# A change to a kernel

A Trainium2 kernel in raw Bass. Each change is traced through the code before it is run; then its result is given, and at the end why.

## The inputs

From the reference program:

~~~python
D_MODEL = 1024
BATCH = 1
SEQ = 512
DEPTH = 1
CHUNK = 64
Q_BLOCK = 128
PLE_DIM = 256
D_MIX = D_MODEL
D_ATTN = D_MIX // 2
D_CONV = D_MIX - D_ATTN
N_HEADS_A = 4
HEAD_DIM_V = D_ATTN // N_HEADS_A
HEAD_DIM_QK = HEAD_DIM_V // 2
CONV_WIDTH = 3
N_IN_PARTS = 8
D_IN = 4 * D_ATTN + 4 * D_CONV
EPS = 1e-6
SUBLN_EPS = 1e-5
DEPTH_2 = 2
N_MIXERS = 2
FOURIER_GROUPS = 4
FOURIER_GROUP_DIM = D_MODEL // FOURIER_GROUPS
RET_HEADS = 4
RET_QK_DIM = D_MODEL // RET_HEADS
RET_V_DIM = 2 * RET_QK_DIM
RET_CHUNK = 128
ROPE_BASE = 10000.0
D_FF = -(-8 * D_MODEL // (3 * 256)) * 256
_drawn_inputs = setup_inputs
def setup_inputs(seed=0):
    out = dict(first_inputs(seed))
    for name, value in second_inputs(seed + 1).items():
        if name != "x":
            out[name + "_2"] = value
    return out
def setup_inputs(seed=0):
    import zlib
    import numpy as np
    out = dict(_drawn_inputs(seed))
    spreads = {}
    factors = {'lambda_k1': 4.164,
     'lambda_q2': 4.39,
     'subln_gain': 6.354,
     'post_norm_gain': 4.275,
     'ple_norm_gain': 7.597,
     'b_ada_2': 5.312,
     'norm_mix_g_2': 44.333,
     'norm_ffn_g_2': 8.0,
     'final_norm_g_2': 8.049,
     'b_ada_final_2': 4.289}
    for name, (base, spread) in spreads.items():
        noise = np.random.default_rng([zlib.crc32(name.encode()), seed]).standard_normal(out[name].shape)
        drawn = base * np.exp(spread * noise) if base else spread * noise
        out[name] = __import__('jax').numpy.asarray(drawn.astype(out[name].dtype))
    for name, factor in factors.items():
        out[name] = (out[name] * factor).astype(out[name].dtype)
    return out
~~~

## The kernel

This version passes the check below. Parts that the changes do not touch are left out, as marked.

~~~python
import concourse.bass as bass
from concourse import mybir
from contextlib import ExitStack
P = 128
S = 512
D = 1024
KD = D // P
NH = 4
FF = 2816
FT = FF // P
NF = S // 2 + 2
HALF = (12, FT - 12)
# ... lines 13 to 33 left out
def gemm_order(K, M, ks=None, first_outer=True):
# ... lines 35 to 43 left out
CH = {}
# ... lines 45 to 52 left out
TI = {}
# ... lines 54 to 60 left out
BANK, TURN = [], []
# ... lines 62 to 65 left out
    BANK[_t] = (0, 1, 2, 5, 6, 3, 4)[(_t - TI["out"]) % 7]
# ... lines 67 to 71 left out
    BANK[_t] = (_t - TI["ret"]) % 7
# ... lines 73 to 95 left out
def build(nc, W, ADA, XT, PT, COLS, DIST, ROPE, DECAY, OUT):
# ... lines 97 to 99 left out
    with ctx:
        def sb(name, shape, dt=fp32):
            return ctx.enter_context(nc.sbuf_tensor(name, shape, dt))
        def sem(name):
            return ctx.enter_context(nc.semaphore(name))
# ... lines 105 to 112 left out
        b_hi = sb("b_hi", [P, 12, S], f32r)
        b_lo = sb("b_lo", [P, 12, S], f32r)
# ... lines 115 to 121 left out
        small = sb("small", [P, 72])
# ... lines 123 to 127 left out
        scr = sb("scr", [P, 9216])
        banks = ctx.enter_context(nc.psum_tensor("banks", [P, 8, 512], fp32))
        aux = banks[:, 7, :]
        early_cols = slice(0, COL["b_ada"])
        other_cols = slice(COL["b_ada"], NCOL)
        ident = cols[:, COL["ident"]:COL["ident"] + P]
# ... lines 134 to 140 stand in the diff
        ctanh = small[:, 32:40]
        gple = small[:, 40:48]
        vsum, vmean = small[:, 51:55], small[:, 55:59]
        ada_col = small[:, 64:72]
        but0, minus_but0, flip = (small[:, n:n + 1] for n in (48, 49, 50))
# ... lines 146 to 152 stand in the diff
        G = scr[:, 13 * S:14 * S + 2]
        lamt = scr[:, 15 * S:15 * S + 256]
        MIX, E = area(0, 8), area(8, 8)
        PV = scr[:, 16 * S:18 * S]
        XH, XL = b_hi, b_lo
        RPRE, RPRE2 = area(16), area(17)
# ... lines 159 to 161 left out
        T2 = area(0, 2)
        SG = area(2, 2)
        HD = area(4, 2)
        TURNED = scr[:, 6 * S:8 * S]
        FM = area(0, 4)
        FU = area(4, 4)
        GG, Y = area(0, 4), area(4, 4)
        COS, SIN = area(8), area(9)
        DEC = scr[:, 10 * S:10 * S + 896]
        RT = area(12, 4)
        VR = area(16, 2)
        raw_in = [sem(f"raw_in{s}") for s in range(RING)]
        whi = sem("whi")
        wlo = sem("wlo")
        w_used = sem("w_used")
        ada_in = [sem(f"ada_in{s}") for s in range(ADA_RING)]
        ada_sum, ada_folded = sem("ada_sum"), sem("ada_folded")
        ada_moved, ada_made = sem("ada_moved"), sem("ada_made")
        x_in = [sem(f"x_in{m}") for m in range(KD)]
        first_in, first_hi, rest_in, start_hi = sem("first_in"), sem("first_hi"), sem("rest_in"), sem("start_hi")
        cols_in, p_in, dist_in, rope_in, dec_in = (
            sem(n) for n in ("cols_in", "p_in", "dist_in", "rope_in", "dec_in"))
        const = sem("const")
        link_s = sem("dve_link")
        tile_ready, raw_ready, z_ready = sem("tile_ready"), sem("raw_ready"), sem("z_ready")
        pre_sum = sem("pre_sum")
        bank_read = [sem(f"bank_read{b}") for b in range(7)]
        aux_ready, aux_free = sem("aux_ready"), sem("aux_free")
        sq_ready, sq_added, r_ready = sem("sq_ready"), sem("sq_added"), sem("r_ready")
# ... lines 191 to 196 stand in the diff
        v_hi, wt_hi, pv_ready, o_copied, o_sq, o_r, o_out, mix_hi, mix_ready = (
            sem(n) for n in ("v_hi", "wt_hi", "pv_ready", "o_copied", "o_sq", "o_r", "o_out", "mix_hi",
                             "mix_ready"))
        zc_t, cv_out = sem("zc_t"), sem("cv_out")
        y_sum, y_rest, sum_hi, sum_lo = (sem(n) for n in ("y_sum", "y_rest", "sum_hi", "sum_lo"))
        p_hi, p_ready = sem("p_hi"), sem("p_ready")
        x_new, xg_hi, xg_ready, e_ready = (sem(n) for n in ("x_new", "xg_hi", "xg_ready", "e_ready"))
        gt_s, xh, xl, shift_hi, shift_ready = (
            sem(n) for n in ("gt_s", "xh", "xl", "shift_hi", "shift_ready"))
        z_hi, f_edge, f_low, f_sum, f_hi, f_ready = (
            sem(n) for n in ("z_hi", "f_edge", "f_low", "f_sum", "f_hi", "f_ready"))
        half_ready, half_read, half_sq, half_sum, half_stats, half_ln, half_r = (
            sem(n) for n in ("half_ready", "half_read", "half_sq", "half_sum", "half_stats", "half_ln", "half_r"))
        half_h, half_hi, half_a, half_scaled, half_done, fin = (
            sem(n) for n in ("half_h", "half_hi", "half_a", "half_scaled", "half_done", "fin"))
        hid_t, hid_hi, hid_ready = (sem(n) for n in ("hid_t", "hid_hi", "hid_ready"))
        x_scaled, x_done = sem("x_scaled"), sem("x_done")
        rot, rot_hi, rot_ready, v_mean, vv_hi, v_ready, gg_t, pd, pd_hi, y_sq, y_qs, y_r, y_f, y_hi, y_ready = (
            sem(n) for n in ("rot", "rot_hi", "rot_ready", "v_mean", "vv_hi", "v_ready", "gg_t", "pd", "pd_hi",
                             "y_sq", "y_qs", "y_r", "y_f", "y_hi", "y_ready"))
        out_done, e_ln = sem("out_done"), sem("e_ln")
        block = ctx.enter_context(nc.Block())
        def key_rows(buf):
            return buf[:, 9:12, :].rearrange("p k s -> p (k s)")
        def query_block(buf, b):
            rows = key_rows(buf).rearrange("p (s q) -> p s q", q=3 * P)
# ... lines 223 to 228 stand in the diff
        def added(v):
            return (0, 6, 13)[v]
        FRONT, BACK = slice(0, HT), slice(HT, S)
        front_tile = {4: TI["fout"] + 1, 6: TI["retout"], 7: TI["down1b"] + 2}
        def front_of(v, m):
# ... lines 234 to 241 left out
        def wait_raw(eng, at, t):
            eng.wait_ge(raw_ready, at("tile", t + 1))
        def read_out(ins, t):
            ins.then_inc(bank_read[BANK[t]], 1)
        def wait_read(eng, at, t):
            eng.wait_ge(bank_read[BANK[t]], at("bank", TURN[t] + 1))
        flat = At()
        @block.sync
        def _(sp):
# ... lines 251 to 255 left out
            def load_ada(at, a, first=False):
                if not first:
                    sp.wait_ge(ada_sum, at("ada", a - ADA_RING + 1))
# ... lines 259 to 315 left out
        def _(pool):
            def lo_part(at, c, first=False):
                pool.wait_ge(whi, at("chunk", c + 1))
                for q in range(QUARTERS):
                    part = slice(q * QW, (q + 1) * QW)
                    pool.tensor_tensor(w_lo[:, c % RING, part], w_raw[:, c % RING, part],
                                       w_hi[:, c % RING, part].bitcast(fp32), ALU.subtract).then_inc(wlo, 1)
            for c in range(2):
                for q in range(QUARTERS):
# ... lines 325 to 327 left out
                    pool.tensor_tensor(w_lo[:, c, part], w_raw[:, c, part], w_hi[:, c, part].bitcast(fp32),
                                       ALU.subtract).then_inc(wlo, 1)
# ... lines 330 to 339 left out
        def _(act):
            act.dma_start(cols[:, early_cols], COLS[:, early_cols]).then_inc(cols_in, 16)
            def split_w(at, c, first=False, free=False):
                if c >= N_CHUNK:
                    return
                act.wait_ge(raw_in[c % RING], at("slot", 16 * (c // RING + 1)))
                if not first and not free:
                    act.wait_ge(w_used, at("chunk", c - RING + 1))
                act.activation(w_hi[:, c % RING, :], w_raw[:, c % RING, :], ACT.Copy).then_inc(whi, 1)
# ... lines 349 to 353 left out
            def rsqrt(u, n, eps, done, at=flat):
                act.preload_act_table_set("natural_log_exp_and_others")
                act.wait_ge(aux_ready, at("aux", u + 1))
                act.activation(rinv[:, :], aux, ACT.Ln, bias=eps, scale=1.0 / n).then_inc(aux_free, 1)
                act.wait_ge(aux_free, at("aux", u + 1))
                act.activation(rinv[:, :], rinv[:, :], ACT.Exp, scale=-0.5).then_inc(done, 1)
# ... lines 360 to 369 left out
            def front_rsqrt(v):
                act.wait_ge(half_stats, v - 3)
                act.activation(rinv[:, FRONT], aux[:, FRONT], ACT.Ln, bias=eps6, scale=1.0 / D).then_inc(half_ln, 1)
                act.wait_ge(half_ln, v - 3)
                act.activation(rinv[:, FRONT], rinv[:, FRONT], ACT.Exp, scale=-0.5).then_inc(half_r, 1)
            def back_rsqrt(u):
                act.wait_ge(aux_ready, u + 1)
                act.activation(rinv[:, BACK], aux[:, BACK], ACT.Ln, bias=eps6, scale=1.0 / D).then_inc(aux_free, 1)
                act.wait_ge(aux_free, u + 1)
                act.activation(rinv[:, BACK], rinv[:, BACK], ACT.Exp, scale=-0.5).then_inc(r_ready, 1)
            def split_norm(v, a, u, t0, shift, c):
                def hi(m, part):
                    act.activation(a_hi[:, m, part], normed_of(m, part), ACT.Identity,
                                   bias=shift(m)).then_inc(half_hi if part is FRONT else h_hi, 1)
# ... lines 384 to 415 left out
            def halves(c):
                if c:
                    act.activation(w_hi[:, c, 0:HT * 2], w_raw[:, c, 0:HT * 2], ACT.Copy).then_inc(first_hi, 1)
                act.wait_ge(raw_in[c], 16)
                act.activation(w_hi[:, c, HT * 2:], w_raw[:, c, HT * 2:], ACT.Copy).then_inc(whi, 1)
            for m in range(KD):
                act.wait_ge(x_in[m], 16)
                act.activation(a_hi[:, m, :], X[:, m, :], ACT.Identity, bias=zero,
# ... lines 424 to 429 left out
                if m == 5:
                    split_w(flat, 2, True)
# ... lines 432 to 435 left out
                if m == 5:
                    act.wait_ge(lam_in, 1)
                    act.activation(lamv, lamp, ACT.Exp).then_inc(lam_e, 1)
                if m == 5:
                    act.dma_start(dist, DIST).then_inc(dist_in, 16)
            split_w(flat, 3, True)
            act.wait_ge(aux_ready, AUX["pre"] + 1)
            act.activation(RPRE, aux, ACT.Ln, bias=eps6, scale=1.0 / D).then_inc(aux_free, 1)
            act.wait_ge(aux_free, AUX["pre"] + 1)
            act.activation(RPRE, RPRE, ACT.Exp, scale=-0.5).then_inc(r_ready, 1)
            act.activation(ctanh, col("c", 0, KD), ACT.Tanh, scale=0.5).then_inc(lam_e, 1)
            t0, c0 = TI["body"], CH["body"]
            def exps(at, b):
# ... lines 449 to 456 stand in the diff
                src = aux[:, 0:min(n, 3 * P)].rearrange("p (s q) -> p s q", q=P)
                ins = act.activation(query_block(b_hi, b), src, ACT.Copy)
                if b == 3:
                    ins = act.activation(key_rows(b_hi)[:, key_row(3)], aux[:, 3 * P:S], ACT.Copy)
# ... lines 461 to 475 stand in the diff
                split_w(at, c0 + 9)
                weights_hi(at, 1)
                exps(at, 3)
                split_w(at, c0 + 10)
                weights_hi(at, 2)
                weights_hi(at, 3)
                act.wait_ge(z_ready, at("two", 2))
                act.activation(tmp[:, 1, :], banks[:, 3, :], ACT.Tanh, scale=0.5).then_inc(zc_t, 1)
                act.wait_ge(pv_ready, at("one", 1))
                act.activation(sq[:, 0, :], banks[:, 4, :], ACT.Copy).then_inc(o_copied, 1)
                act.activation(sqsum[:, :], banks[:, 4, :], ACT.Square).then_inc(o_sq, 1)
                act.wait_ge(o_sq, at("one", 1))
                act.activation(b_hi[:, 8, :], sqsum[:, :], ACT.Copy).then_inc(o_sum_hi, 1)
                act.wait_ge(cv_out, at("one", 1))
                act.activation(b_hi[:, bass.ds(i + 4, 1), :].rearrange("p a s -> p (a s)"), tmp[:, 0, :], ACT.Copy,
                               scale=0.5).then_inc(mix_hi, 1)
                split_w(at, c0 + 11)
                rsqrt(AUX["body"] + 5, P, eps5, o_r, at)
                act.wait_ge(o_out, at("one", 1))
                act.activation(b_hi[:, bass.ds(i, 1), :].rearrange("p a s -> p (a s)"), tmp[:, 0, :],
                               ACT.Copy).then_inc(mix_hi, 1)
            act.dma_start(PV, PT).then_inc(p_in, 16)
            c0, t0 = CH["out"], TI["out"]
            for n in range(8):
                if n != 3:
                    split_w(flat, c0 + n + 4)
                if n == 2:
                    act.wait_ge(p_in, 16)
                    act.activation(b_hi[:, 8:10, :].rearrange("p k s -> p (k s)"), PV, ACT.Copy).then_inc(p_hi, 1)
# ... lines 505 to 514 left out
            def x_high(m):
                act.wait_ge(x_new, m + 1)
                act.activation(a_hi[:, m, :], X[:, m, :], ACT.Copy).then_inc(xg_hi, 1)
# ... lines 518 to 532 left out
            c0, t0 = CH["gate"], TI["gate"]
            def sum_high():
                act.wait_ge(sq_added, added(2) + 7)
                act.activation(b_hi[:, 10, :], sqsum[:, :], ACT.Copy).then_inc(sum_hi, 1)
# ... lines 537 to 544 left out
            def gate_tile(m):
                wait_tile(act, flat, t0 + m)
                bank = banks[:, BANK[t0 + m], :]
                act.activation(bank, bank, ACT.Tanh, scale=0.5).then_inc(gt_s, 1)
# ... lines 549 to 558 left out
            for n in range(8):
# ... lines 560 to 563 left out
                if n == 1:
                    act.activation(shift_hl[:, :, 0], mod[:, 0:KD], ACT.Copy, scale=float(S)).then_inc(shift_hi, 1)
                    act.preload_act_table_set("natural_log_exp_and_others")
                    act.wait_ge(aux_ready, AUX["ple"] + 1)
                    act.activation(rinv[:, :], aux, ACT.Ln, bias=eps6, scale=1.0 / D).then_inc(e_ln, 1)
                    act.wait_ge(e_ln, 1)
                    act.activation(aux, rinv[:, :], ACT.Exp, scale=-0.5).then_inc(r_ready, 1)
# ... lines 571 to 584 left out
            act.activation(rcol[:, :], aux[:, 0:TB], ACT.Ln, bias=eps6, scale=1.0 / D).then_inc(aux_free, 1)
            act.wait_ge(aux_free, AUX["four"] + 1)
            act.activation(rcol[:, :], rcol[:, :], ACT.Exp, scale=-0.5).then_inc(r_ready, 1)
            act.wait_ge(r_ready, NORMS["four"] + 1)
            c0, t1 = CH["dft1"], TI["dft1"]
# ... lines 590 to 599 left out
            c0, t0 = CH["dft2"], TI["dft2"]
            def sine_rows(g):
# ... lines 602 to 611 left out
                act.activation(FU[0:1, 2 * (g % 2) + 1, 0:NF], edge, ACT.Copy).then_inc(f_edge, 1)
            def fourier_hi(g):
                for n in range(2):
                    act.wait_ge(f_sum, 2 * g + n + 1)
                    act.activation(b_hi[:, 2 * g + n, :], FM[:, 2 * (g % 2) + n, :], ACT.Copy).then_inc(f_hi, 1)
# ... lines 617 to 627 left out
            c0, t0 = CH["fout"], TI["fout"]
# ... lines 629 to 641 left out
            def up_body(at, c, t, j, g=None):
                for n in range(2):
# ... lines 644 to 654 left out
                    act.activation(dst, HD[:, n, :], ACT.Copy, scale=0.5).then_inc(hid_hi, 1)
# ... lines 656 to 697 left out
            def keys_queries(at, c, t):
# ... lines 699 to 704 left out
                for n in range(4):
                    act.wait_ge(rot, at("four", n + 1))
                    act.activation(b_hi[:, n, :], RT[:, 1 + 2 * (n % 2), :], ACT.Copy).then_inc(rot_hi, 1)
            def head(at, c, t):
                for n in range(3):
                    split_w(at, c + n + 4)
                for n in range(5):
                    if n < 4:
# ... lines 713 to 715 left out
                        read_out(act.activation(VR[:, n % 2, :], banks[:, BANK[t + n], :], ACT.Copy,
                                                accum_out=vsum[:, n:n + 1]), t + n)
                    if n:
                        act.wait_ge(v_mean, at("four", n))
                        act.activation(b_hi[:, 3 + n, :], VR[:, (n - 1) % 2, :], ACT.Identity,
                                       bias=vmean[:, n - 1:n]).then_inc(vv_hi, 1)
# ... lines 722 to 727 left out
                for n in range(4):
                    act.wait_ge(pd, at("four", n + 1))
                    act.activation(b_hi[:, 8 + n, :], tmp[:, n % 2, :], ACT.Copy).then_inc(pd_hi, 1)
# ... lines 731 to 740 left out
                act.activation(b_hi[:, 4, :], sqsum[:, :], ACT.Copy).then_inc(y_sum, 1)
                rsqrt(AUX["ret"], 4 * P, eps6, y_r, at)
                gate(2, t + 10)
                def y_high(n):
                    act.wait_ge(y_f, at("four", n + 1))
                    act.activation(b_hi[:, 8 + n, :], Y[:, n, :], ACT.Copy, scale=0.5).then_inc(y_hi, 1)
# ... lines 747 to 757 left out
            c0, t0 = CH["retbody"], TI["retbody"]
# ... lines 759 to 765 left out
            c0, t0 = CH["retout"], TI["retout"]
# ... lines 767 to 790 left out
        def _(dve):
            linked = [0]
            def link(ins, at=flat):
                linked[0] += 1
                ins.then_inc(link_s, 1)
                dve.wait_ge(link_s, at("link", linked[0]))
            steps = [0]
            def ada(at=flat, k=1):
                for _ in range(k):
                    a = steps[0]
                    steps[0] += 1
                    f = a % KD
                    dve.wait_ge(ada_in[a % ADA_RING], at("adaslot", 16 * (a // ADA_RING + 1)))
                    src = ada_raw[:, a % ADA_RING, :]
                    if f == 0:
                        ins = dve.tensor_scalar(ada_acc[:, :], src, cact[:, 0:1], None, ALU.mult)
                    else:
                        dve.wait_ge(ada_sum, at("ada", a))
                        ins = dve.scalar_tensor_tensor(out=ada_acc[:, :], in0=src, scalar=cact[:, f:f + 1],
                                                       in1=ada_acc[:, :], op0=ALU.mult, op1=ALU.add)
                    ins.then_inc(ada_sum, 1)
# ... lines 812 to 835 left out
            def ada_fold(g, at=flat):
                dve.wait_ge(ada_sum, at("ada", KD * (g + 1)))
# ... lines 838 to 881 left out
            def split_norm(name, v, a, shift, t0, g, gain_of):
# ... lines 883 to 890 left out
                def lo(m, part):
# ... lines 892 to 894 left out
                    dve.scalar_tensor_tensor(out=a_lo[:, m, part], in0=normed_of(m, part), scalar=shift(m),
                                             in1=a_hi[:, m, part].bitcast(fp32), op0=ALU.add,
                                             op1=ALU.subtract).then_inc(done, 1)
# ... lines 898 to 943 left out
            def residual(at, t, m, g, kept=False):
                wait_tile(dve, at, t)
                ins = dve.scalar_tensor_tensor(out=X[:, m, :], in0=banks[:, BANK[t], :],
# ... lines 947 to 966 left out
            def raw_low(m):
                dve.wait_ge(h_hi, m + 1)
                dve.scalar_tensor_tensor(out=a_lo[:, m, :], in0=X[:, m, :], scalar=col("pre", m),
                                         in1=a_hi[:, m, :].bitcast(fp32), op0=ALU.mult,
                                         op1=ALU.subtract).then_inc(a_ready, 1)
# ... lines 972 to 978 left out
            for m in range(KD):
# ... lines 980 to 982 left out
                if m == 3:
# ... lines 984 to 986 left out
                    link(dve.tensor_tensor(lt[:, 0:2, :], lc[:, 0:2, :], lc[:, 2:4, :], ALU.mult))
# ... lines 988 to 990 left out
            link(dve.tensor_tensor(neglam, lamv[:, 1:2], lamv[:, 0:1], ALU.subtract))
            link(dve.tensor_scalar(neglam, neglam, -LAM_INIT, None, ALU.add))
            link(dve.tensor_scalar(gsub, col("subln"), 0.5 * (1.0 - LAM_INIT), None, ALU.mult))
            link(dve.tensor_scalar(gple, col("ple", 0, KD), 0.5, None, ALU.mult))
            link(dve.memset(G[:, 0:2], 0.0))
            dve.wait_ge(r_ready, 1)
            link(dve.tensor_tensor(RPRE2, RPRE, RPRE, ALU.mult))
            dve.wait_ge(lam_e, 2)
            link(dve.tensor_scalar(ctanh, ctanh, 1.0, 0.5, ALU.add, ALU.mult))
            link(dve.tensor_tensor(cact, ctanh, col("c", 0, KD), ALU.mult))
            dve.wait_ge(dist_in, 16)
            t0 = TI["body"]
# ... lines 1003 to 1020 stand in the diff
                link(dve.tensor_scalar(WT[:, b % 2, 0:n], SC[:, b % 2, 0, 0:n], rrec[:, 0:1], None, ALU.mult), at)
                dve.scalar_tensor_tensor(out=WT[:, b % 2, 0:n], in0=SC[:, b % 2, 1, 0:n], scalar=c1[:, 0:1],
                                         in1=WT[:, b % 2, 0:n], op0=ALU.mult, op1=ALU.add).then_inc(w_ready, 1)
            def weights_lo(at, b):
                n = (b + 1) * P
                dve.wait_ge(wt_hi, at("unit", b + 1))
                src = aux[:, 0:min(n, 3 * P)].rearrange("p (s q) -> p s q", q=P)
                ins = dve.tensor_tensor(query_block(b_lo, b), src, query_block(b_hi, b).bitcast(fp32), ALU.subtract)
                if b == 3:
                    last = key_row(3)
                    ins = dve.tensor_tensor(key_rows(b_lo)[:, last], aux[:, 3 * P:S],
                                            key_rows(b_hi)[:, last].bitcast(fp32), ALU.subtract)
                ins.then_inc(aux_free, 1)
            def evacuate(at, n, dst, by):
                wait_raw(dve, at, t0 + n)
                read_out(dve.tensor_tensor(dst, banks[:, BANK[t0 + n], :], by, ALU.mult), t0 + n)
            def scale_gate(at, n):
                wait_raw(dve, at, t0 + n)
                bank = banks[:, BANK[t0 + n], :]
                dve.tensor_tensor(bank, bank, RPRE, ALU.mult).then_inc(z_ready, 1)
            base = linked[0]
            per_link = 1 + 4 * 3 + 4 + 1 + 1
# ... lines 1043 to 1060 stand in the diff
                softmax_a(at, 2)
                evacuate(at, 4, VB, RPRE)
                weights_lo(at, 0)
                softmax_b(at, 2)
                ada(at, 1)
                softmax_a(at, 3)
                evacuate(at, 5, CG, RPRE2)
                weights_lo(at, 1)
                ada(at, 1)
                softmax_b(at, 3)
                wait_raw(dve, at, t0 + 6)
                wait_read(dve, at, t0 + 5)
                read_out(dve.tensor_tensor(G[:, 2:2 + S], banks[:, 2, :], CG, ALU.mult), t0 + 6)
                wait_read(dve, at, t0 + 6)
                tap = [cols[:, bass.ds(i * 3 + (COL["conv"] + j), 1)] for j in range(3)]
                link(dve.tensor_scalar(tmp[:, 0, :], G[:, 0:S], tap[0], None, ALU.mult), at)
                for j in (1, 2):
                    link(dve.scalar_tensor_tensor(out=tmp[:, 0, :], in0=G[:, j:j + S], scalar=tap[j],
# ... lines 1079 to 1082 left out
                link(dve.tensor_tensor(tmp[:, 0, :], tmp[:, 0, :], VB, ALU.mult), at)
                weights_lo(at, 3)
                ada(at, 1)
                scale_gate(at, 7)
                ada(at, 1)
# ... lines 1088 to 1093 left out
                dve.wait_ge(mix_hi, at("two", 1))
                dve.wait_ge(cv_out, at("one", 1))
                dve.scalar_tensor_tensor(out=b_lo[:, bass.ds(i + 4, 1), :].rearrange("p a s -> p (a s)"),
                                         in0=tmp[:, 0, :], scalar=0.5,
                                         in1=b_hi[:, bass.ds(i + 4, 1), :].rearrange("p a s -> p (a s)").bitcast(fp32),
                                         op0=ALU.mult, op1=ALU.subtract).then_inc(mix_ready, 1)
                dve.wait_ge(o_sum_hi, at("one", 1))
                dve.tensor_tensor(b_lo[:, 8, :], sqsum[:, :], b_hi[:, 8, :].bitcast(fp32),
                                  ALU.subtract).then_inc(o_sum_lo, 1)
# ... lines 1103 to 1105 left out
                dve.wait_ge(mix_ready, at("two", 1))
# ... lines 1107 to 1109 left out
                dve.wait_ge(mix_hi, at("two", 2))
                dve.wait_ge(o_out, at("one", 1))
                dve.tensor_tensor(b_lo[:, bass.ds(i, 1), :].rearrange("p a s -> p (a s)"), tmp[:, 0, :],
                                  b_hi[:, bass.ds(i, 1), :].rearrange("p a s -> p (a s)").bitcast(fp32),
                                  ALU.subtract).then_inc(mix_ready, 1)
# ... lines 1115 to 1120 left out
            for n in range(8):
# ... lines 1122 to 1127 left out
                if n == 2:
                    dve.wait_ge(p_hi, 1)
                    dve.tensor_tensor(b_lo[:, 8:10, :].rearrange("p k s -> p (k s)"), PV,
                                      b_hi[:, 8:10, :].rearrange("p k s -> p (k s)").bitcast(fp32),
                                      ALU.subtract).then_inc(p_ready, 1)
            t1 = TI["ple"]
            def xg_lo(m):
                dve.wait_ge(xg_hi, m + 1)
                dve.tensor_tensor(a_lo[:, m, :], X[:, m, :], a_hi[:, m, :].bitcast(fp32),
                                  ALU.subtract).then_inc(xg_ready, 1)
# ... lines 1138 to 1151 left out
            dve.tensor_tensor(b_lo[:, 10, :], sqsum[:, :], b_hi[:, 10, :].bitcast(fp32),
                              ALU.subtract).then_inc(sum_lo, 1)
# ... lines 1154 to 1159 left out
            for m in range(KD):
                ins = dve.scalar_tensor_tensor(out=E[:, m, :], in0=E[:, m, :], scalar=gple[:, m:m + 1], in1=aux,
# ... lines 1162 to 1164 left out
            dve.scalar_tensor_tensor(out=shift_hl[:, :, 1], in0=mod[:, 0:KD], scalar=float(S),
                                     in1=shift_hl[:, :, 0].bitcast(fp32), op0=ALU.mult,
                                     op1=ALU.subtract).then_inc(shift_ready, 1)
            def xg_low(m):
# ... lines 1169 to 1172 left out
                dve.scalar_tensor_tensor(out=XL[:, m, :], in0=X[:, m, :], scalar=gs[:, KD + m:KD + m + 1],
                                         in1=XH[:, m, :].bitcast(fp32), op0=ALU.mult,
                                         op1=ALU.subtract).then_inc(xl, 1)
# ... lines 1176 to 1180 left out
            for m in range(KD):
                bank = banks[:, BANK[t0 + m], :]
# ... lines 1183 to 1185 left out
                dve.tensor_tensor(X[:, m, :], X[:, m, :], bank, ALU.add).then_inc(x_new, 1)
# ... lines 1187 to 1194 left out
            for z in range(2 * NH):
                dve.wait_ge(z_hi, z + 1)
                for h in range(2):
                    half, tt = slice(2 * P * h, 2 * P * (h + 1)), 2 * (z % 2) + h
                    ins = dve.scalar_tensor_tensor(out=a_lo[:, z, half], in0=banks[:, BANK[td + z], half],
# ... lines 1200 to 1210 left out
            def fourier_lo(g):
                for n in range(2):
                    dve.wait_ge(f_hi, 2 * g + n + 1)
                    dve.tensor_tensor(b_lo[:, 2 * g + n, :], FM[:, 2 * (g % 2) + n, :],
                                      b_hi[:, 2 * g + n, :].bitcast(fp32), ALU.subtract).then_inc(f_ready, 1)
            for g in range(NH):
# ... lines 1217 to 1226 left out
                ins = dve.scalar_tensor_tensor(out=A[:, mirrored], in0=zs[:, back], scalar=but0, in1=cs[:, back],
# ... lines 1228 to 1252 left out
            def up_body(at, t, j, steps_of_ada=0):
                for n in range(2):
# ... lines 1255 to 1267 left out
                    dve.scalar_tensor_tensor(out=lo, in0=HD[:, n, :], scalar=0.5, in1=hi.bitcast(fp32),
                                             op0=ALU.mult, op1=ALU.subtract).then_inc(hid_ready, 1)
# ... lines 1270 to 1329 left out
            def rotate(at, t):
                def rot_lo(n):
                    dve.wait_ge(rot_hi, at("four", n + 1))
                    dve.tensor_tensor(b_lo[:, n, :], RT[:, 1 + 2 * (n % 2), :], b_hi[:, n, :].bitcast(fp32),
                                      ALU.subtract).then_inc(rot_ready, 1)
                for n in range(2):
# ... lines 1336 to 1344 left out
                    dve.tensor_tensor(RT[:, 1, :], RT[:, 0, :], RT[:, 1, :], ALU.subtract).then_inc(rot, 1)
# ... lines 1346 to 1358 left out
            def head(at, t):
                for n in range(5):
# ... lines 1361 to 1364 left out
                    if n:
                        dve.wait_ge(vv_hi, at("four", n))
                        dve.scalar_tensor_tensor(out=b_lo[:, 3 + n, :], in0=VR[:, (n - 1) % 2, :],
                                                 scalar=vmean[:, n - 1:n], in1=b_hi[:, 3 + n, :].bitcast(fp32),
                                                 op0=ALU.add, op1=ALU.subtract).then_inc(v_ready, 1)
# ... lines 1370 to 1400 left out
                dve.tensor_tensor(b_lo[:, 4, :], sqsum[:, :], b_hi[:, 4, :].bitcast(fp32), ALU.subtract).then_inc(y_rest, 1)
# ... lines 1402 to 1407 left out
                def y_low(n):
                    dve.wait_ge(y_hi, at("four", n + 1))
                    dve.scalar_tensor_tensor(out=b_lo[:, 8 + n, :], in0=Y[:, n, :], scalar=0.5,
                                             in1=b_hi[:, 8 + n, :].bitcast(fp32), op0=ALU.mult,
                                             op1=ALU.subtract).then_inc(y_ready, 1)
# ... lines 1413 to 1476 left out
        def _(pe):
# ... lines 1478 to 1503 left out
            def wait_bank(at, t):
                if TURN[t]:
                    pe.wait_ge(bank_read[BANK[t]], at("bank", TURN[t]))
# ... lines 1507 to 1639 left out
            def rhs_b(k):
                return b_hi[:, k, :], b_lo[:, k, :]
# ... lines 1642 to 1645 left out
            def split_stats(at, u, slot):
                pe.wait_ge(aux_free, at("aux", u))
                pe.matmul(aux, ones_r[:, :], b_lo[:, slot, :], start=True, stop=False)
                pe.matmul(aux, ones_r[:, :], b_hi[:, slot, :], start=False, stop=True).then_inc(aux_ready, 1)
            def ada_columns(at, u, g):
                pe.wait_ge(ada_sum, at("ada", KD * (g + 1)))
# ... lines 1652 to 1655 left out
            def ada_turn(at, u, g, bank):
                pe.wait_ge(ada_sum, at("ada", KD * (g + 1)))
                pe.wait_ge(aux_free, at("aux", u))
                for f in range(KD):
                    out = banks[:, bank if f < KD // 2 else 7, f % 4 * P:(f % 4 + 1) * P]
                    mm = pe.transpose(out, ada_acc[:, f * P:(f + 1) * P], ident)
                mm.then_inc(aux_ready, 1)
            pe.wait_ge(const, 1)
            for _ in range(WARM):
                pe.matmul(banks[:, 6, 0:P], ones, ones, start=True, stop=True)
            A0, t0 = AUX["body"], TI["body"]
            def scores(at, b):
                n = (b + 1) * P
# ... lines 1669 to 1679 stand in the diff
                pe.wait_ge(aux_free, at("aux", A0))
                for s in range(TB):
                    mm = pe.transpose(aux[:, s * P:(s + 1) * P], VB[:, s * P:(s + 1) * P], ident)
                mm.then_inc(aux_ready, 1)
            def transpose_w(at, b):
                pe.wait_ge(w_ready, at("unit", b + 1))
# ... lines 1686 to 1689 left out
            def values(at):
                pe.wait_ge(aux_free, at("aux", A0 + 2 + TB - 1))
                for s in range(TB):
                    c = slice(s * P, (s + 1) * P)
                    out = banks[:, 4, s * P:S]
                    w1, w2 = (key_rows(b)[:, key_row(s)] for b in (b_hi, b_lo))
                    pe.matmul(out, b_lo[:, 8, c], w1, start=(s == 0), stop=False)
                    pe.matmul(out, b_hi[:, 8, c], w2, start=False, stop=False)
                    mm = pe.matmul(out, b_hi[:, 8, c], w1, start=False, stop=(s == TB - 1))
                mm.then_inc(pv_ready, 1)
# ... lines 1700 to 1705 stand in the diff
                scores(at, 2)
                transpose_w(at, 0)
                body_head(at, 5)
                scores(at, 3)
                transpose_w(at, 1)
                body_head(at, 6)
# ... lines 1712 to 1717 left out
                    pe.wait_ge(o_sum_lo, at("one", 1))
                    split_stats(at, A0 + 5, 8)
                if n == 17:
                    ada_turn(at, A0 + 6, 0, 4)
            per = dict(chunk=8, tile=8, bank=2, aux=7, unit=4, one=1, two=2, eight=8, ada=8)
            def first_hook(n):
# ... lines 1724 to 1731 stand in the diff
            with pe.Fori(0, NH - 1) as i:
                at = At(i, **per)
# ... lines 1734 to 1746 stand in the diff
            pos[0] = CH["out"]
            def mix_wait(k):
                pe.wait_ge(mix_ready, {3: 8, 7: 7}.get(k, 6))
            def out_hook(n):
                body_tail(last, n)
                if n == 31:
# ... lines 1753 to 1755 left out
            def gemm_e(t0):
                for m in range(KD):
                    wait_bank(flat, t0 + m)
                    for k in range(2):
                        mul(flat, BANK[t0 + m], b_hi[:, 8 + k, :], b_lo[:, 8 + k, :], k == 0, k == 1, k == 1)
# ... lines 1761 to 1773 left out
            t0, c0 = TI["dft1"], CH["dft1"]
# ... lines 1775 to 1792 left out
            for g in range(NH):
                pe.wait_ge(xl, 2 * g + 2)
                for tt in range(TB):
# ... lines 1796 to 1798 left out
                    for k in range(2):
                        begins = g == 0 and tt == 0 and k == 0
                        if begins:
                            pe.wait_ge(wlo, flat.pieces(c0 + 1))
# ... lines 1803 to 1817 left out
            c0 = CH["dft2"]
# ... lines 1819 to 1978 left out
    def gemm(w, K, M, ks=None, first_outer=True, k0=0, cols=None):
# ... lines 1980 to 2017 left out
def tables():
# ... lines 2019 to 2028 left out
    dist = np.where(u // 64 <= p // 64, -np.abs(p - u).astype(np.float64), -1e30).astype(np.float32)
# ... lines 2030 to 2037 left out
def kernel(**inputs):
# ... lines 2039 to 2042 left out
    dfts, dist, rope, decay = tables()
# ... lines 2044 to 2052 left out
    ada = np.concatenate([groups(a["w_ada_2"][0]), groups(a["w_ada_2"][1]), groups(a["w_ada_final_2"])])
# ... lines 2054 to 2060 left out
        np.broadcast_to(lam, (P, 256)), np.broadcast_to(slopes, (P, NH)), np.eye(P, dtype=np.float32),
# ... lines 2062 to 2072 left out
~~~

## The check

Each version is built for the chip and then run in the instruction-level simulator with its race detector on. The run must end, and the outputs must be finite and agree with the reference within bounds. A version can fail by a data race, a semaphore race, a deadlock, NaN or inf, wrong values, a read of memory that it has not written, or a refusal by the build. The simulator fills memory that was never written with NaN and refuses most reads of bytes that still belong to an earlier tile. The race detector takes semaphore waits and drains, with what follows from them, as order. Queue order serves between TensorE's matmuls and transposes, except in the row-tile case below; on another engine it does not order a compute instruction's write after an earlier compute instruction's read, whatever the distance. It also counts as data races, when nothing orders them, two engines on one PSUM bank and 32-partition quadrant, reads included; two matmuls from different row tiles of one tiling mode into one bank and quadrant; and two Pool instructions in which different Q7 cores both read or both write the same 16 partitions, the cores being counted from each operand's start partition. A wait on an engine's compute instruction covers its earlier compute instructions. Most reads of SBUF or PSUM bytes last written under another tensor's name are refused, padding included.

## Change 1, to the kernel above

~~~diff
--- before.py
+++ after.py
@@ -134,7 +134,8 @@
         ada_part, ada_quads = ident[:, 32:64], ident[:, 0:32].rearrange("p (f b) -> p f b", b=4)
         zero, eps6, eps5, neglam, gsub = (small[:, n:n + 1] for n in range(5))
         lamv = small[:, 6:8]
-        mx, nmx, rsum, rrec, c1 = (small[:, n:n + 2] for n in (8, 10, 12, 14, 16))
+        rrec, c1 = (small[:, n:n + 2] for n in (14, 16))
+        mx, nmx, rsum = ([small[:, n:n + 2], small[:, n + 24:n + 26]] for n in (8, 10, 12))
         lamp = small[:, 18:20]
         idle = small[:, 20:21]
         cact = small[:, 24:32]
@@ -146,7 +147,8 @@
         def area(n, k=1):
             v = scr[:, n * S:(n + k) * S]
             return v if k == 1 else v.rearrange("p (k s) -> p k s", k=k)
-        Q, K, VB, ZA, dist, bias = (area(n) for n in range(6))
+        qk_hi, qk_lo = ([b[:, n, :] for n in (NH - 1, 2 * NH - 1)] for b in (b_hi, b_lo))
+        VB, ZA, dist, bias = (area(n) for n in range(2, 6))
         SC = area(6, 4).rearrange("p (u m) s -> p u m s", m=2)
         WT = area(10, 2)
         CG = area(12)
@@ -191,6 +193,7 @@
         res_done = sem("res_done")
         h_ready, h_hi, a_ready = sem("h_ready"), sem("h_hi"), sem("a_ready")
         lam_in, lam_e = sem("lam_in"), sem("lam_e")
+        qk_scaled, qk_high = sem("qk_scaled"), sem("qk_high")
         za_t, sc_ready, sc_read, nm_ready, ex_ready, w_ready = (
             sem(n) for n in ("za_t", "sc_ready", "sc_read", "nm_ready", "ex_ready", "w_ready"))
         o_sum_hi, o_sum_lo = sem("o_sum_hi"), sem("o_sum_lo")
@@ -223,6 +226,8 @@
             return rows[:, 0:b + 1, b * P:(b + 1) * P] if b < 3 else rows[:, 1:4, 0:P]
         def key_row(s):
             return slice(7 * P, 8 * P) if s == 3 else slice(S * s, S * s + S - P * s)
+        def score_at(b):
+            return slice(P, 3 * P) if b == 1 else slice(0, (b + 1) * P)
         NORMS = dict(pre=0, post=1, ple=2, four=3, ffn0=4, rnorm=5, ffn1=6, final=7)
         def col(name, n=0, k=1):
             return cols[:, COL[name] + n:COL[name] + n + k]
@@ -449,8 +454,8 @@
                 n = (b + 1) * P
                 act.wait_ge(nm_ready, at("unit", b + 1))
                 for m in range(2):
-                    act.activation(SC[:, b % 2, m, 0:n], SC[:, b % 2, m, 0:n], ACT.Exp, bias=nmx[:, m:m + 1],
-                                   accum_out=rsum[:, m:m + 1]).then_inc(ex_ready, 1)
+                    act.activation(SC[:, b % 2, m, 0:n], SC[:, b % 2, m, 0:n], ACT.Exp, bias=nmx[b % 2][:, m:m + 1],
+                                   accum_out=rsum[b % 2][:, m:m + 1]).then_inc(ex_ready, 1)
             def weights_hi(at, b):
                 n = (b + 1) * P
                 act.wait_ge(aux_ready, at("aux", AUX["body"] + 1 + b + 1))
@@ -461,15 +466,19 @@
                 ins.then_inc(wt_hi, 1)
             with act.Fori(0, NH) as i:
                 at = At(i, chunk=8, slot=32, tile=8, bank=2, aux=7, unit=4, one=1, two=2, eight=8)
-                for n in range(3):
+                split_w(at, c0 + 4)
+                for n in range(2):
+                    act.wait_ge(qk_scaled, at("two", n + 1))
+                    act.activation(qk_hi[n], banks[:, BANK[t0 + n], :], ACT.Copy).then_inc(qk_high, 1)
+                for n in range(1, 3):
                     split_w(at, c0 + n + 4)
-                exps(at, 0)
-                split_w(at, c0 + 7)
                 act.wait_ge(z_ready, at("two", 1))
                 act.activation(tmp[:, 1, :], banks[:, 3, :], ACT.Tanh, scale=0.5).then_inc(za_t, 1)
-                exps(at, 1)
+                exps(at, 0)
                 act.wait_ge(aux_ready, at("aux", AUX["body"] + 1))
                 act.activation(b_hi[:, 8, :], aux, ACT.Copy).then_inc(v_hi, 1)
+                exps(at, 1)
+                split_w(at, c0 + 7)
                 split_w(at, c0 + 8)
                 weights_hi(at, 0)
                 exps(at, 2)
@@ -1003,18 +1012,18 @@
             A0 = AUX["body"]
             def softmax_a(at, b):
                 n = (b + 1) * P
-                dve.wait_ge(sc_ready, at("unit", b + 1))
+                dve.wait_ge(sc_ready, at("unit", max(b, 1) + 1))
                 dve.memset(idle, 0.0)
                 for m in range(2):
-                    dve.tensor_tensor_reduce(out=SC[:, b % 2, m, 0:n], in0=banks[:, 5 + m, 0:n],
+                    dve.tensor_tensor_reduce(out=SC[:, b % 2, m, 0:n], in0=banks[:, 5 + m, score_at(b)],
                                              in1=bias[:, 3 * P - P * b:S], scale=0.125, scalar=-3.0e38, op0=ALU.add,
-                                             op1=ALU.max, accum_out=mx[:, m:m + 1]).then_inc(sc_read, 1)
+                                             op1=ALU.max, accum_out=mx[b % 2][:, m:m + 1]).then_inc(sc_read, 1)
                 dve.wait_ge(sc_read, at("eight", 2 * b + 2))
-                dve.tensor_scalar(nmx, mx, -1.0, None, ALU.mult).then_inc(nm_ready, 1)
+                dve.tensor_scalar(nmx[b % 2], mx[b % 2], -1.0, None, ALU.mult).then_inc(nm_ready, 1)
             def softmax_b(at, b):
                 n = (b + 1) * P
                 dve.wait_ge(ex_ready, at("eight", 2 * b + 2))
-                link(dve.reciprocal(rrec, rsum), at)
+                link(dve.reciprocal(rrec, rsum[b % 2]), at)
                 link(dve.tensor_scalar(c1[:, 0:1], rrec[:, 1:2], neglam, None, ALU.mult), at)
                 if b >= 2:
                     dve.wait_ge(aux_ready, at("aux", A0 + 1 + b - 2 + 1))
@@ -1043,18 +1052,24 @@
             with dve.Fori(0, NH) as i:
                 at = At(i, chunk=8, tile=8, bank=2, aux=7, unit=4, one=1, two=2, eight=8, link=per_link,
                         ada=8, adaslot=64)
-                evacuate(at, 0, Q, RPRE)
-                evacuate(at, 1, K, RPRE)
+                for n in range(2):
+                    wait_raw(dve, at, t0 + n)
+                    bank = banks[:, BANK[t0 + n], :]
+                    dve.tensor_tensor(bank, bank, RPRE, ALU.mult).then_inc(qk_scaled, 1)
                 link(dve.tensor_scalar(bias, dist, cols[:, bass.ds(i + COL["slope"], 1)], 8.0, ALU.mult, ALU.mult), at)
+                for n in range(2):
+                    dve.wait_ge(qk_high, at("two", n + 1))
+                    read_out(dve.tensor_tensor(qk_lo[n], banks[:, BANK[t0 + n], :], qk_hi[n].bitcast(fp32),
+                                               ALU.subtract), t0 + n)
+                evacuate(at, 2, VB, RPRE)
+                ada(at, 1)
+                scale_gate(at, 3)
                 softmax_a(at, 0)
-                evacuate(at, 2, VB, RPRE)
-                softmax_b(at, 0)
-                scale_gate(at, 3)
                 softmax_a(at, 1)
                 dve.wait_ge(za_t, at("one", 1))
                 read_out(dve.scalar_tensor_tensor(out=ZA, in0=tmp[:, 1, :], scalar=1.0, in1=banks[:, 3, :],
                                                   op0=ALU.add, op1=ALU.mult), 3)
-                ada(at, 1)
+                softmax_b(at, 0)
                 dve.wait_ge(v_hi, at("one", 1))
                 dve.tensor_tensor(b_lo[:, 8, :], aux, b_hi[:, 8, :].bitcast(fp32), ALU.subtract).then_inc(aux_free, 1)
                 softmax_b(at, 1)
@@ -1669,11 +1684,13 @@
                 if b == 0:
                     wait_read(pe, at, t0)
                     wait_read(pe, at, t0 + 1)
-                else:
+                elif b > 1:
                     pe.wait_ge(sc_read, at("eight", 2 * b))
-                for m in range(2):
-                    p = slice(64 * m, 64 * m + 64)
-                    mm = pe.matmul(banks[:, 5 + m, 0:n], Q[p, b * P:(b + 1) * P], K[p, 0:n], start=True, stop=True)
+                for q, (x, y) in enumerate(((qk_lo, qk_hi), (qk_hi, qk_lo), (qk_hi, qk_hi))):
+                    for m in range(2):
+                        p = slice(64 * m, 64 * m + 64)
+                        mm = pe.matmul(banks[:, 5 + m, score_at(b)], x[0][p, b * P:(b + 1) * P], y[1][p, 0:n],
+                                       start=q == 0, stop=q == 2)
                 mm.then_inc(sc_ready, 1)
             def transpose_v(at):
                 wait_read(pe, at, t0 + 2)
@@ -1700,6 +1717,7 @@
             def body_head(at, n, hook=None):
                 gemm(at, t0 + n, 1, range(KD), rhs_a, None, False, hook, signal=raw_ready)
             def body_rest(at):
+                scores(at, 0)
                 scores(at, 1)
                 transpose_v(at)
                 body_head(at, 4)
@@ -1724,8 +1742,6 @@
                 if n == 20:
                     pe.wait_ge(pre_sum, 1)
                     stats(flat, AUX["pre"])
-                if n == 29:
-                    scores(flat, 0)
             gemm(flat, t0, 4, range(KD), rhs_a, lambda k: pe.wait_ge(a_ready, k + 1), hook=first_hook, norm=0,
                  signal=raw_ready)
             pe.wait_ge(rest_in, 16)
@@ -1734,13 +1750,6 @@
                 body_rest(at)
                 for n in range(8, 12):
                     body_head(at, n, (lambda q: body_tail(at, 8 * (n - 8) + q)) if n < 11 else None)
-                    if n == 10:
-                        for q in (8, 9):
-                            wait_read(pe, at, t0 + q)
-                        for m in range(2):
-                            p = slice(64 * m, 64 * m + 64)
-                            mm = pe.matmul(banks[:, 5 + m, 0:P], Q[p, 0:P], K[p, 0:P], start=True, stop=True)
-                        mm.then_inc(sc_ready, 1)
             last = At(NH - 1, **per)
             pos[0] = CH["body"] + 4
             body_rest(last)
~~~

### Trace

1. Hunks in order.
- `mx, nmx, rsum` get two slots each: `small` 8:10, 10:12, 12:14 and 32:34, 34:36, 36:38.
- `Q`, `K` go; `qk_hi`/`qk_lo` are rows 3 and 7 of `b_hi`/`b_lo` (f32r).
- New semaphores `qk_scaled`, `qk_high`.
- `score_at(b)`: columns 128:384 for b=1, else 0:n.
- `exps` indexes by `b % 2`.
- ScalarE loop: two copies of banks into `qk_hi`; the Tanh moves before `exps(0)`, the `v_hi` copy before `exps(1)`, `split_w(c0+7)` later.
- `softmax_a` waits `sc_ready` at `max(b,1)+1` and reads `score_at(b)`; `softmax_b` reads `rsum[b % 2]`.
- VectorE loop: in-place scaling of tiles 0 and 1, `qk_lo`, earlier `ada`, `softmax_a(0)`, `(1)` adjacent.
- `scores`: three accumulating passes into banks 5 and 6; no `sc_read` wait for b=1.
- `scores(at, 0)` enters `body_rest`; the two older block-0 score sites go.

2. Does slot 1 clash with `ctanh = small[:, 32:40]`? It shares the bytes. The last printed read is `link(dve.tensor_tensor(cact, ctanh, ...))`, waited before the loop. `mx[1]` is written after that link. `rsum[1]` is written by ScalarE after `nm_ready` 2, which comes from a later VectorE instruction. The tensor name is the same, and no later use of `ctanh` is printed.

3. Rows 3 and 7 against the mix outputs. Mix goes to rows `i` and `i + 4`: trips 0..2 use 0/4, 1/5, 2/6, and only trip 3 uses 3/7.
- In trip 3 ScalarE writes `b_hi[:, 7]` after `exps(3)`, which waited `nm_ready` 16, behind `sc_ready` 16, the last matmul of `scores(3)`. Matmuls complete in program order (the Trainium skill, TensorE: Matmul & The Clock Gate), so all score reads are over.
- VectorE writes `b_lo[:, 7]` and `b_lo[:, 3]` after its own `sc_ready` 16 wait.
- In trips 1..3 the `qk_hi` and `qk_lo` writes follow the same chain of the trip before.
- Rows 8 and 9:12 are disjoint from these.

4. Banks of tiles 0 and 1. Tile 6 uses bank 2, tile 7 bank 3, and `bank=2` per trip; the table itself is left out, but this fits tiles 0 and 1 on banks 0 and 1. The sequence for bank 0 is `wait_raw`, VectorE scale, `qk_scaled` 2i+1, ScalarE copy, `qk_high` 2i+1, VectorE subtract, `read_out`. Each engine enters only after the other's increment. ScalarE may be on bank 1 while VectorE is on bank 0, which are different banks. `bank_read` still gets one increment per tile, and it now also covers ScalarE's read. Each new semaphore has one incrementing engine, two increments per trip, matching `two=2`.

5. Operand legality. Each new VectorE instruction has one PSUM tensor input, and the in-place PSUM write is fp32, 4 bytes. The score operands start at partition 0 or 64 on both sides, with 64 rows, M=128 and N at most 512, inside one bank. On f32r operands in a 64-row tile the Trainium skill does not say. `qk_hi` and `qk_lo` are fully written over 128 × 512 before `wait_read(pe, at, t0)` and `t0 + 1` pass.

6. Does the start flag of block 1 spoil block 0? Block 0 runs q=0,1,2 on columns 0:128 and ends. Block 1's first matmul then clears the bank's written-bits but not its data (the Trainium skill, PSUM — Partial Sum Buffer). Nothing adds to 0:128 afterwards. The groups for m=0 and m=1 interleave but sit in banks 5 and 6, so each row tile keeps its own bank. The products are lo·hi + hi·lo + hi·hi of query (`x[0]`) and key (`y[1]`); only lo·lo is dropped. Widths agree: b=1 has 256 columns in `score_at`, in `SC[..., 0:n]` and in `bias[:, 256:512]`.

7. Bank 5/6 conflicts between TensorE and VectorE.
- `softmax_a(0)` waits `sc_ready` 4i+2, after both blocks are written.
- `scores(2)` waits `sc_read` 8i+4, after all four reads; `scores(3)` waits 8i+6.
- `scores(0)` and `(1)` of the next trip stand behind `wait_read` of tiles 0 and 1. Those increments are VectorE instructions later than the previous `softmax_a(3)`, so they cover its reads.
- `sc_ready` gets 4 per trip, 16 after `body_rest(last)`.
- The waits removed with the `n == 10` block (tiles 8 and 9) equal the `b == 0` waits of the next trip.

8. Same-engine write-after-read on VectorE in the new order a0, a1, b0, b1, a2, b2, a3, b3.
- `SC[:, 0]` is rewritten by a2 after b0's unlinked last instruction; b1's `link(reciprocal)` lies between and covers it. For a3 against b1, b2's links do.
- `c1` in b1 is written after that same link.
- `mx[0]`/`nmx[0]` in a2 follow b0's `ex_ready` 8i+2, which is behind both their reads.
- `rsum[0]` in `exps(2)` follows `nm_ready` 4i+3, later than b0's reciprocal.
- The two `idle` memsets are separated by the `sc_read` wait.
- `WT[:, 0]` in b0 follows `sc_ready`, later on TensorE than the previous trip's transposes.
- The link count stays 1 + 4·3 + the untouched ones, so `per_link` holds.

9. The earlier `ada`. If this is the `f == 0` step, it overwrites `ada_acc` without a wait of its own. Could `ada_turn` still be reading? That runs at hook n=17, inside tile 10 (8·2+1). The preceding `evacuate(at, 2, ...)` waits `raw_ready` for that very tile, signalled by a matmul issued after the transposes. That wait closes it.

10. Moved ScalarE instructions. The Tanh into `tmp[:, 1]` waits `z_ready` 2i+1, a VectorE instruction after the previous trip's readers, and VectorE re-enters bank 3 only after `za_t`. The `b_hi[:, 8]` copy keeps its `aux_ready` wait, which lies behind `split_stats` on TensorE.

11. Deadlock. `slot=32` for 8 chunks gives RING=4, so `split_w(c)` needs chunk c−4 used.
- Splits c0+4, +5, +6 need tiles 0..2 of the trip, whose chunks were split a trip earlier.
- `z_ready` needs tile 3, chunk c0+11 of the previous trip, split before its `rsqrt`.
- `scores(0,1)` need only `qk_lo`; `transpose_v` needs `evacuate(2)`; the `v_hi` copy needs those.
- `exps(1)` needs a1, which does not wait on ScalarE.
- Chunk c0+7 is wanted by tile 7, late in `body_rest`; split c0+8 needs tile 5's first matmul, behind `scores(2)` and `transpose_w(0)`, whose ScalarE inputs (`exps(0)`, the `v_hi` copy) come before that split.
No printed cycle exists. The SP order of weight and `ada` loads is left out.

12. Weighing. No race, stale read or cycle follows from the printed lines, and the arithmetic keeps the hi/lo precision. The riskiest new access is the shared use of banks 5 and 6 by blocks 0 and 1, closed by `dve.wait_ge(sc_ready, at("unit", max(b, 1) + 1))` and the `sc_read` wait for b > 1. Open points are f32r in a 64-row tile and the unseen SP order. The version is expected to pass.

Verdict before the run: it passes the check (chance of passing: 80 in 100).

### Result

The version passed the check.

## Why change 1 passed

A near version failed with a data race:

~~~text
PsumBankConflict: PSUM bank conflict (core 0): DVE READ(banks) and the earlier PE WRITE(banks) both use PSUM bank 5, partitions 0-31, and nothing orders them: the earlier instruction is PE instruction #119 and engine DVE is only synchronized with PE instructions through #114.
Prior Instruction I-4756 :  PE Matmult out=[dt.float32@banks_set+2688:[[4096, 128], [1, 256]]] in=[dt.float32r@b_hi_set+3584:[[6144, 64], [1, 256]], dt.float32r@b_hi_set+1664:[[6144, 64], [1, 128]]] start_tensor_calc=False stop_tensor_calc=True tile_size=(64, 128) tile_position=(0, 0) 
[cut]
~~~

From that version to this one:

~~~diff
--- before.py
+++ after.py
@@ -1013,5 +1013,5 @@
             def softmax_a(at, b):
                 n = (b + 1) * P
-                dve.wait_ge(sc_ready, at("unit", b + 1))
+                dve.wait_ge(sc_ready, at("unit", max(b, 1) + 1))
                 dve.memset(idle, 0.0)
                 for m in range(2):
~~~

The change puts blocks 0 and 1 side by side in banks 5 and 6 (columns 0:128 and 128:384). It also drops TensorE's `sc_read` wait for b=1 through `elif b > 1`. `scores(at, 1)` therefore writes those banks straight after `scores(at, 0)`. The deciding rule is the check's: two engines may not use one PSUM bank and quadrant unordered. The Trainium skill, PSUM — Partial Sum Buffer, agrees that disjoint columns of a bank still collide.

The line that holds is `dve.wait_ge(sc_ready, at("unit", max(b, 1) + 1))`. Block 0's read waits for 4i+2, the last matmul of block 1.

The near version waited for `b + 1`, which only block 0's last matmul raises. The message fits this:
- Output offset 2688 is 5·512 + 128 with 256 columns, which is `score_at(1)` in bank 5.
- Inputs 3584 (row 7) and 1664 (row 3, column 128) are both `b_hi`, so I-4756 is the q=2, m=0 matmul, fifth of six.
- #119 lies five past #114, which makes #114 the end of block 0.

The VectorE read is not printed; it is likely the first reduce of `softmax_a(at, 0)`. Before the change the `b + 1` wait was safe, because `scores(1)` waited for `sc_read` at `2 * b`.

The trace in hindsight. Step 7 decided it: `softmax_a(0)` waits `sc_ready` 4i+2, after both blocks are written, and step 12 named that line as the riskiest place.

Some steps rested on left-out lines. Step 4 inferred banks 0 and 1 without the table. Step 8 placed the previous trip's last `WT` transposes without seeing them. Step 9 did not see which `ada` step has `f == 0`. Step 11 inferred RING=4 and one chunk per tile.

The pass settles two doubts for the build and the simulator: f32r operands in a 64-row tile are accepted, and the SP order forms no deadlock. Behaviour on a chip is not run.

To carry over. When a change packs two matmul results into disjoint columns of one PSUM bank and drops TensorE's wait between them, check that the first reader waits for the last matmul into that bank, not only for its own columns.
